# A change to a kernel

A Trainium2 kernel in Tile. Each change is traced through the code before it is run; then its result is given, and at the end why.

## The inputs

From the reference program:

~~~python
D_MODEL = 1024
BATCH = 1
SEQ = 1024
DEPTH = 1
CHUNK = 64
Q_BLOCK = 128
SB_HEADS = 16
SB_HEAD_DIM = D_MODEL // SB_HEADS
SB_WIDTH = SB_HEADS * SB_HEAD_DIM
CONV_WIDTH = D_MODEL
CONV_K = 3
N_BRANCH = 2
FFN_HIDDEN = -(-8 * D_MODEL // (3 * 256)) * 256
IN_WIDTH = 3 * SB_WIDTH + 3 * CONV_WIDTH + N_BRANCH * D_MODEL
EPS = 1e-6
kernel_name = "stickbreak_shortconv_griffin_adaln_block"
_drawn_inputs = setup_inputs
def setup_inputs(seed: int = 0) -> dict:
    key = jax.random.key(seed)
    ks = jax.random.split(key, 18)
    f32 = jnp.float32
    def nrm(k, shape, fan_in):
        return jax.random.normal(k, shape, f32) * (fan_in ** -0.5)
    def gain(k, shape):
        return 1.0 + 0.02 * jax.random.normal(k, shape, f32)
    return {
        "x": jax.random.normal(ks[0], (BATCH, SEQ, D_MODEL), f32),
        "c": jax.random.normal(ks[1], (BATCH, D_MODEL), f32),
        "ada_w": nrm(ks[2], (DEPTH, D_MODEL, 6 * D_MODEL), D_MODEL),
        "ada_b": 0.02 * jax.random.normal(ks[3], (DEPTH, 6 * D_MODEL), f32),
        "ln1_g": gain(ks[4], (DEPTH, D_MODEL)),
        "w_in": nrm(ks[5], (DEPTH, D_MODEL, IN_WIDTH), D_MODEL),
        "q_norm_g": gain(ks[6], (DEPTH, SB_HEAD_DIM)),
        "k_norm_g": gain(ks[7], (DEPTH, SB_HEAD_DIM)),
        "conv_w": nrm(ks[8], (DEPTH, CONV_K, CONV_WIDTH), CONV_K),
        "w_branch_a": nrm(ks[9], (DEPTH, SB_WIDTH, D_MODEL), SB_WIDTH),
        "w_branch_b": nrm(ks[10], (DEPTH, CONV_WIDTH, D_MODEL), CONV_WIDTH),
        "w_out": nrm(ks[11], (DEPTH, D_MODEL, D_MODEL), D_MODEL),
        "ln2_g": gain(ks[12], (DEPTH, D_MODEL)),
        "w_ffn_gate": nrm(ks[13], (DEPTH, D_MODEL, FFN_HIDDEN), D_MODEL),
        "w_ffn_up": nrm(ks[14], (DEPTH, D_MODEL, FFN_HIDDEN), D_MODEL),
        "w_ffn_down": nrm(ks[15], (DEPTH, FFN_HIDDEN, D_MODEL), FFN_HIDDEN),
    }
def setup_inputs(seed=0):
    import zlib
    import numpy as np
    out = dict(_drawn_inputs(seed))
    spreads = {}
    factors = {'ln1_g': 2.738, 'q_norm_g': 8.0, 'k_norm_g': 8.0, 'ln2_g': 5.273}
    for name, (base, spread) in spreads.items():
        noise = np.random.default_rng([zlib.crc32(name.encode()), seed]).standard_normal(out[name].shape)
        drawn = base * np.exp(spread * noise) if base else spread * noise
        out[name] = __import__('jax').numpy.asarray(drawn.astype(out[name].dtype))
    for name, factor in factors.items():
        out[name] = (out[name] * factor).astype(out[name].dtype)
    return out
~~~

## The kernel

This version passes the check below. Parts that the changes do not touch are left out, as marked.

~~~python
from contextlib import ExitStack
import numpy as np
import concourse.bass as bass
import concourse.tile as tile
from concourse import mybir
from concourse.masks import make_identity
F32 = mybir.dt.float32
F32R = mybir.dt.float32r
AF = mybir.ActivationFunctionType
ALU = mybir.AluOpType
AX = mybir.AxisListType
PSUM = bass.MemoryType.PSUM
DRAM = bass.MemoryType.DRAM
P = 128
T = 1024
D = 1024
KT = D // P
H = 16
# ... lines 19 to 23 left out
def block_kernel(tc, x, x_t, cols, ada_1, ada_2, ada_row, w_q, w_kv, w_v1, w_cg, w_a, w_b, w_o, w_g, w_u, w_d, out):
    nc = tc.nc
    st = ExitStack()
    const = st.enter_context(tc.tile_pool(name="const", bufs=1, reuse_waits="tile"))
    bigp = st.enter_context(tc.tile_pool(name="bigp", bufs=1, reuse_waits="tile"))
    drp = st.enter_context(tc.tile_pool(name="drp", bufs=1, space=DRAM))
    uid = [0]
    def nm(s):
        uid[0] += 1
        return f"{s}_{uid[0]}"
    def big():
        return bigp.tile([P, KT, 512], F32R, tag="big", bufs=4, name=nm("big"))
    wps = [None, 0]
    def open_w(name, n):
        es = ExitStack()
        wps[:] = [es.enter_context(tc.tile_pool(name=name, bufs=1, reuse_waits="tile")), n]
        return es
    def load_w(src):
        wp, bufs = wps
        raw = gw.tile([P, 1024], F32, tag="raw", bufs=GR, name=nm("raw"))
        nc.sync.dma_start(raw, src)
        hi = wp.tile([P, 1024], F32R, tag="whi", bufs=bufs, name=nm("whi"))
        lo = wp.tile([P, 1024], F32R, tag="wlo", bufs=bufs, name=nm("wlo"))
        nc.scalar.activation(hi, raw, AF.Copy)
        nc.vector.tensor_tensor(out=lo, in0=raw, in1=hi.bitcast(F32), op=ALU.subtract)
        return hi, lo
    d_q = [drp.tile([KT, P, T], F32, name=f"d_q{e}") for e in range(2)]
    d_k = [drp.tile([KT, P, T], F32, name=f"d_k{e}") for e in range(2)]
    d_v = [drp.tile([T + 1, n], F32, name=f"d_v{n}_{e}") for e, n in enumerate((512, 256, 256))]
    d_yb = [[drp.tile([P, KT, 512], F32, name=f"d_yb{e}{n}") for n in range(2)] for e in range(2)]
    d_ya = [drp.tile([P, KT, 512], F32, name=f"d_ya{n}") for n in range(2)]
    d_sga = drp.tile([KT, P, T], F32, name="d_sga")
# ... lines 56 to 63 stand in the diff
    make_identity(nc, ident)
    mk = const.tile([P, D], F32, name="mk")
    nc.gpsimd.memset(mk, 0.0)
    nc.gpsimd.affine_select(out=mk[:, D - P:], in_=mk[:, D - P:], compare_op=ALU.is_ge, fill=1.0, base=-1,
                            pattern=[[-1, P]], channel_multiplier=1)
    one = const.tile([P, 1], F32, name="one")
    nc.vector.memset(one, 1.0)
    nc.scalar.activation(one, one, AF.Sigmoid)
    sel0 = const.tile([P, 30], F32, name="sel0")
    nc.vector.memset(sel0, 0.0)
    nc.vector.memset(sel0[:DH, 14:15], 1.0)
    nc.vector.memset(sel0[DH:, 15:16], 1.0)
    sel = const.tile([P, 30], F32R, name="sel")
    nc.scalar.activation(sel, sel0, AF.Copy)
    nhalf = const.tile([P, 8], F32, name="nhalf")
    nc.vector.memset(nhalf, -0.5)
    cst = const.tile([P, 98], F32, name="cst")
    nc.scalar.dma_start(cst, cols)
    ct, ln1, ln2 = cst[:, 0:8], cst[:, 8:16], cst[:, 16:24]
    acol = cst[:, 24:56].rearrange("p (m k) -> p m k", m=4)
    cw = cst[:, 56:80].rearrange("p (k t) -> p k t", k=8)
    qgc, kgc = cst[:, 80:81], cst[:, 81:82]
# ... lines 86 to 91 stand in the diff
    def rstd_of(ss, scale, pool, w, r=None, eng=nc.gpsimd):
        m = pool.tile([P, 8], F32, tag="rs_m", bufs=3, name=nm("rs_m"))
        if r is None:
            r = pool.tile([P, 8], F32, tag="rs_r", bufs=3, name=nm("rs_r"))[:, :w]
        eng.tensor_scalar(out=m[:, :w], in0=ss, scalar1=scale, scalar2=EPS, op0=ALU.mult, op1=ALU.add)
        nc.gpsimd.tensor_tensor(out=r, in0=m[:, :w], in1=nhalf[:, :w], op=ALU.pow)
        return r
    def half_prod(ps, w, fh, fl):
        wh = w[0].rearrange("p (k m) -> p k m", k=4)
        wl = w[1].rearrange("p (k m) -> p k m", k=4)
        for k in range(4):
            nc.tensor.matmul(ps, wh[:, k, :], fh[:, k, :], start=(k == 0), stop=False)
            nc.tensor.matmul(ps, wh[:, k, :], fl[:, k, :], start=False, stop=False)
            nc.tensor.matmul(ps, wl[:, k, :], fh[:, k, :], start=False, stop=(k == 3))
    def tt(eng, out, a, b, op):
        eng.tensor_tensor(out=out, in0=a, in1=b, op=op)
    psA = ExitStack()
    pps = psA.enter_context(tc.tile_pool(name="psA", bufs=1, space=PSUM, reuse_waits="tile"))
    def ps_pj():
        return pps.tile([P, 512], F32, tag="pj", bufs=6, name=nm("pj"))
    def ps_tr():
        return pps.tile([P, 512], F32, tag="tr", bufs=2, name=nm("tr"))
    md = ps_pj()
    GR, NG, GS, GS2 = 2, 2, 4, 3
    gws = ExitStack()
    gw = gws.enter_context(tc.tile_pool(name="wpl", bufs=1, reuse_waits="tile"))
# ... lines 118 to 128 left out
    xp = sx.enter_context(tc.tile_pool(name="phx", bufs=1, side="right", reuse_waits="tile"))
    sa_ = ExitStack()
    adp = sa_.enter_context(tc.tile_pool(name="adp", bufs=1, side="right", reuse_waits="tile"))
    i0 = len(nc.cur_bb.bb.instructions)
    s1 = ExitStack()
    sp = s1.enter_context(tc.tile_pool(name="start", bufs=1, reuse_waits="tile"))
    xts = xp.tile([P, KT, T], F32, name="xts")
    def xt(k, n=None):
        ns = slice(0, T) if n is None else slice(n * 512, n * 512 + 512)
        return xts[:, k, ns]
    xqs = [bigp.tile([P, 4, D], F32, tag="big", bufs=4, name=nm("xq")) for n in range(2)]
# ... lines 140 to 155 left out
    def load_wq(qt):
        wp, bufs = wps
        raw = gw.tile([P, 1024], F32, tag="raw", bufs=GR, name=nm("raw"))
        nc.sync.dma_start(raw, w_kv[qt // 4, qt % 4])
        hi = wp.tile([P, 1024], F32R, tag="whi", bufs=bufs, name=nm("whi"))
        lo = wp.tile([P, 1024], F32R, tag="wlo", bufs=bufs, name=nm("wlo"))
# ... lines 162 to 164 left out
    def split_hi(k):
        cs = slice(k % 2 * 512, k % 2 * 512 + 512)
        nc.scalar.activation(wq[k // 2][0][:, cs], wraw[k // 2][:, cs], AF.Copy)
    def split_lo(k):
        cs = slice(k % 2 * 512, k % 2 * 512 + 512)
        hi, lo = wq[k // 2]
        nc.vector.tensor_tensor(out=lo[:, cs], in0=wraw[k // 2][:, cs], in1=hi[:, cs].bitcast(F32), op=ALU.subtract)
    def split_w(q):
        hi, lo = wq[q]
# ... lines 174 to 212 left out
    def norm_x(k, *n):
        src = xt(k, *n)
        nc.vector.scalar_tensor_tensor(out=src, in0=src, scalar=a1[:, k:k + 1],
                                       in1=rsp[n[0]] if n else rs, op0=ALU.mult, op1=ALU.mult)
    def make_hi(k, n):
        src = xt(k, n)
        nc.scalar.activation(hh[n][:, k, :], src, AF.Identity, bias=mod[:, 0, k:k + 1])
    def make_lo(k, n):
        src = xt(k, n)
        nc.vector.scalar_tensor_tensor(out=hl[n][:, k, :], in0=src, scalar=mod[:, 0, k:k + 1],
                                       in1=hh[n][:, k, :].bitcast(F32), op0=ALU.add, op1=ALU.subtract)
    def mm_tok(ps, i, w, k0, k1, parts=(0, 1, 2)):
        n, t0 = i // 4, (i % 4) * P
        for k in range(k0, k1):
            wh = w[k // 2][0][:, (k % 2) * 512:(k % 2) * 512 + 512]
            wl = w[k // 2][1][:, (k % 2) * 512:(k % 2) * 512 + 512]
            sh = hh[n][:, k, t0:t0 + P]
            sl = hl[n][:, k, t0:t0 + P]
# ... lines 231 to 278 left out
    s2 = ExitStack()
    ap = s2.enter_context(tc.tile_pool(name="pha", bufs=1, reuse_waits="tile"))
    s2b = ExitStack()
    mp = s2b.enter_context(tc.tile_pool(name="phm", bufs=1, side="right", reuse_waits="tile"))
# ... lines 283 to 309 left out
    def finish_k(ps, i, ch):
        sq = gw.tile([P, 512], F32, tag="wlo", bufs=GS, name=nm("qsq"))
        nc.scalar.activation(sq, ps, AF.Square)
        ss = ap.tile([P, 8], F32, tag="qss", bufs=3, name=nm("qss"))
# ... lines 314 to 320 left out
        tr = ps_tr()
# ... lines 322 to 324 left out
        hi, lo = hl_[:, 0], hl_[:, 1]
        nc.scalar.activation(hi, tr, AF.Identity, scale=kgc)
# ... lines 327 to 337 left out
    tails = []
# ... lines 339 to 369 left out
    ftp = ftx.enter_context(tc.tile_pool(name="phft", bufs=1, side="right", reuse_waits="tile"))
# ... lines 371 to 375 left out
    def g_raw(src):
        raw = gw.tile([P, 1024], F32, tag="raw", bufs=GR, name=nm("raw"))
        last_raw[0] = nc.sync.dma_start(raw, src)
        return raw
    last_raw = [None]
    split_at = [gw]
    def g_split(src):
        split_at.append(split_at.pop(0))
        hi, lo = (split_at[0].tile([P, 512], F32R, tag=t_, bufs=GS if split_at[0] is gw else GS2, name=nm(t_))
# ... lines 385 to 390 left out
        ps = g_bank()
# ... lines 392 to 397 left out
    pre = {}
    def first_two(g):
        sec, j = gates[g]
        raw = g_raw(w_of(sec, j))
        return g_prod(g_split(raw[:, :512]), 0), g_prod(g_split(raw[:, 512:]), 1)
    for g in range(NG):
        pre[g] = first_two(g)
# ... lines 405 to 407 left out
    def two_raw(g):
        sec, j = gates[g]
        return g_raw(w_of(sec, j)), g_raw(w_of(sec, j + 4))
    s2.close()
    sw.close()
    sg_ = ExitStack()
    gp = sg_.enter_context(tc.tile_pool(name="phg1", bufs=1, reuse_waits="tile"))
    split_at.append(gp)
# ... lines 416 to 419 left out
    def g_big():
        return gp.tile([P, T + 2], F32, tag="uu", bufs=2, name=nm("uu"))
    def mods_later():
        csb, cab = g_big()[:, :D], gp.tile([P, D], F32, tag="tr", bufs=2, name=nm("cab"))
        nad = 0
        nc.scalar.dma_start(cab, ada_row[0:1, :].broadcast_to([P, D]))
        nc.scalar.activation(csb, cab, AF.Sigmoid)
        tt(nc.vector, cab, cab, csb, ALU.mult)
        yield
        for q, sec in enumerate(SECS):
            ms = gp.tile([P, 8], F32, tag="msum", bufs=2, name=nm("msum"))
            for k in range(KT):
                tag = ("uu", "sq", "uu", "sq", "tr")[nad % 5]
                ad = g_big()[:, :D] if tag == "uu" else gp.tile([P, D], F32, tag=tag, bufs=2, name=nm("ad"))
                nad += 1
                nc.scalar.dma_start(ad, ada_2[q, k])
                nc.vector.tensor_tensor_reduce(out=ad, in0=ad, in1=cab, scale=1.0, scalar=0.0, op0=ALU.mult,
                                               op1=ALU.add, accum_out=ms[:, k:k + 1])
# ... lines 438 to 456 stand in the diff
    ml = mods_later()
    uu = []
    nss = [0, 0]
    ccs = {}
    def g_tile():
        return gp.tile([P, 512], F32, tag="t", bufs=2, name=nm("gt"))
    def put_q(c, m, n):
        sq2, hl_ = (gp.tile([P, 2, 512], F32R, tag=t_, bufs=2, name=nm("gt")) for t_ in ("sq", "tr"))
        hi, lo, sh, sl = hl_[:, 0], hl_[:, 1], sq2[:, 0], sq2[:, 1]
        nc.scalar.activation(hi, c, AF.Identity, scale=qgc)
        nc.vector.scalar_tensor_tensor(out=lo, in0=c, scalar=qgc, in1=hi.bitcast(F32), op0=ALU.mult, op1=ALU.subtract)
        nc.scalar.activation(c, c, AF.Square)
        nc.scalar.activation(sh, c, AF.Copy)
        tt(nc.vector, sl, c, sh.bitcast(F32), ALU.subtract)
        for e, t in ((0, hi), (1, lo)):
            nc.scalar.dma_start(d_q[e][m, :, n * 512:(n + 1) * 512], t.bitcast(F32))
        pmm.append((m, n, sh, sl))
    def sum_q(m, n, *sq):
        for t in sq:
            nc.tensor.matmul(ssq[n], sel[:, 14 - 2 * m:30 - 2 * m], t, start=(nss[n] == 0), stop=(nss[n] == 15))
            nss[n] += 1
    def end_q():
        ss = [g_tile()[:H] for n in range(2)]
        for n in range(2):
            nc.scalar.activation(ss[n], ssq[n], AF.Copy)
        yield
        tr = g_bank()
        for i in range(8):
            nc.tensor.transpose(tr[:, i * H:(i + 1) * H], ss[i // 4][:, i % 4 * P:(i % 4 + 1) * P], ident[:H, :H])
        ms = gp.tile([P, 8, H], F32, name="ms16")
# ... lines 487 to 516 left out
    for g, (sec, j) in enumerate(gates):
        raw, raw2 = raws
        p1, p2 = pre[g] if g in pre else (g_prod(g_split(raw[:, :512]), 0), g_prod(g_split(raw[:, 512:]), 1))
        a11, a12, a21, a22 = raw[:, :512], raw[:, 512:], raw2[:, :512], raw2[:, 512:]
        s1, s2_, s3, s4 = (gp.tile([P, 512], F32, tag=f"ws{q}", bufs=1, name=nm("ws")) for q in range(4))
# ... lines 522 to 527 left out
        c11, c21, c12, c22 = (gp.tile([P, 512], F32, tag=f"c{q}", bufs=2, name=nm("c")) for q in range(4))
# ... lines 529 to 552 left out
        p6 = g_prod(g_split(s2_), 5)
# ... lines 554 to 584 left out
    pps = psB.enter_context(tc.tile_pool(name="psB", bufs=1, space=PSUM, reuse_waits="tile"))
    fpool = ExitStack()
    fp = fpool.enter_context(tc.tile_pool(name="phf", bufs=1, reuse_waits="tile"))
    fqpool = ExitStack()
    ptp = fqpool.enter_context(tc.tile_pool(name="php", bufs=1, side="right", reuse_waits="tile"))
    fq = fqpool.enter_context(tc.tile_pool(name="phg", bufs=1, side="right", reuse_waits="tile"))
    s3 = ExitStack()
    bp = s3.enter_context(tc.tile_pool(name="phb", bufs=1, reuse_waits="tile"))
    NPT = 5
    pts = [ptp.tile([P, D], F32, name=f"pt{j}") for j in range(NPT)]
    def att_load(h):
        pr, e0 = h // 2, (h % 2) * DH
        sqt = bp.tile([P, T], F32R, tag="sq", bufs=2, name=nm("sqt"))
# ... lines 598 to 604 left out
        if h % 2 == 0:
            d, c0 = (d_v[0], pr * P) if h < 8 else (d_v[1 + (h - 8) // 4], pr % 2 * P)
# ... lines 607 to 611 left out
    def att_dv(h):
# ... lines 613 to 616 left out
        vt = vts[h] = bp.tile([P, KT, P], F32R, tag="vt", bufs=2, name=nm("vt"))
# ... lines 618 to 624 left out
    def turn_vlast(e, vl):
        tr = pps.tile([P, 512], F32, tag="tr", bufs=NTR, name=nm("tr"))
# ... lines 627 to 656 left out
    def att_trans(h, i):
        pt, off = ptof.pop((h, i)), D - (i + 1) * P
        for b0 in range(0, i + 1, 4):
            nb = min(4, i + 1 - b0)
            key = (h, i // 2, b0 // 4)
            if key not in ats:
                ats[key] = (bp.tile([P, 4, 256], F32R, tag="ath", bufs=3, name=nm("ath")),
                            bp.tile([P, 4, 256], F32R, tag="atl", bufs=3, name=nm("atl")))
            th, tl = ats[key]
            tr = pps.tile([P, 512], F32, tag="tr", bufs=NTR, name=nm("tr"))
            for j in range(nb):
                nc.tensor.transpose(tr[:, j * P:(j + 1) * P], pt[:, off + (b0 + j) * P:off + (b0 + j + 1) * P], ident)
            c0 = (i % 2) * P
            src = tr[:, :nb * P].rearrange("p (j t) -> p j t", t=P)
# ... lines 671 to 674 left out
    def att_av(h, g):
        pr, e0 = h // 2, (h % 2) * DH
        vt = vts[h]
        o = pps.tile([P, 256], F32, tag="o", bufs=1, name=nm("o"))
        for j in range(2 * g + 2):
            c0 = P if j == 2 * g + 1 else 0
# ... lines 681 to 685 left out
        for e in range(2):
            nc.scalar.activation(tmp[:, e * P:(e + 1) * P], o[:DH, e * P:(e + 1) * P], AF.Identity,
                                 bias=vlast[:, h, 2 * g + e:2 * g + e + 1])
        nc.vector.tensor_tensor(out=yv, in0=o[DH:], in1=tmp, op=ALU.add)
        hf, c0 = g // 2, (g % 2) * 256
        nc.sync.dma_start(d_ya[hf][e0:e0 + DH, pr, c0:c0 + 256], yv)
        yield (2 * g + 2) * 0.22
    NZ, NTR, NPJ, DAV, KQ = 2, 3, 2, 3, 2
# ... lines 694 to 719 left out
    def load_ch(src):
        raw = g_raw(src)
        return g_split(raw[:, :512]), g_split(raw[:, 512:])
    def mm_ch(ps, w, ah, al, k0=0, k1=KT):
        for k in range(k0, k1):
            wh, wl = (v[:, (k % 4) * P:(k % 4 + 1) * P] for v in w[k // 4])
            rh_, rl_ = (a[k] if isinstance(a, list) else a[:, k, :] for a in (ah, al))
            nc.tensor.matmul(ps, wh, rh_, start=(k == 0), stop=False)
            nc.tensor.matmul(ps, wh, rl_, start=False, stop=False)
            nc.tensor.matmul(ps, wl, rh_, start=False, stop=(k == KT - 1))
    def fillers():
        for e in range(2):
            w = []
            for j in range(2):
                with tc.issue_after(lastld[0].ins) if e else ExitStack():
                    raw = g_raw(w_v1[e, j])
                w += [g_split(raw[:, :512]), g_split(raw[:, 512:])]
            for i in range(8):
                n, t0 = i // 4, (i % 4) * P
                ps = ps_f()[:, :256]
                for k in range(KT):
                    if k == 4:
                        yield 1.3
                    wh, wl = (v[:, (k % 2) * 256:(k % 2) * 256 + 256] for v in w[k // 2])
                    sh, sl = hh[n][:, k, t0:t0 + P], hl[n][:, k, t0:t0 + P]
# ... lines 745 to 813 left out
    while True:
        with tc.high_priority():
            ca_ = next(at_, None)
        if ca_ is None:
            break
        ta += ca_
        with tc.issue_after(lastz[0].ins):
            fill(min(ta * ratio, FILL - TAIL))
    fill(FILL - TAIL)
    with tc.issue_after(lastav[0].ins):
# ... lines 824 to 843 stand in the diff
    for n in range(2):
        for k in range(KT):
            yr = fp.tile([P, 512], F32, tag="yr", bufs=2, name=nm("yr"))
            nc.sync.dma_start(yr, d_ya[n][:, k, :])
            tag, bufs = slots[n * KT + k]
            ya2 = bp.tile([P, 2, 512], F32R, tag=tag, bufs=bufs, name=nm("ya"))
            h_, l_ = ya2[:, 0], ya2[:, 1]
            nc.scalar.activation(h_, yr, AF.Copy)
            tt(nc.vector, l_, yr, h_.bitcast(F32), ALU.subtract)
            yah[n][k], yal[n][k] = h_, l_
# ... lines 854 to 860 stand in the diff
            nc.sync.dma_start(sa, d_sga[m, :, n * 512:(n + 1) * 512])
            mb = fp.tile([P, 512], F32, tag="st", bufs=3, name=nm("mb"))
            nc.sync.dma_start(mb, d_mb[m, :, n * 512:(n + 1) * 512])
            ps = ps_f()
            mm_ch(ps, w, yah[n], yal[n])
            nc.vector.tensor_tensor(out=sa, in0=ps, in1=sa, op=ALU.mult)
            nc.vector.tensor_tensor(out=sa, in0=sa, in1=mb, op=ALU.add)
            if m == 0:
                mh[n] = big()
                mlo[n] = big()
            nc.scalar.activation(mh[n][:, m, :], sa, AF.Copy)
            nc.vector.tensor_tensor(out=mlo[n][:, m, :], in0=sa, in1=mh[n][:, m, :].bitcast(F32), op=ALU.subtract)
    s3.close()
    fpool.close()
    gws.close()
    psB.close()
    psD = ExitStack()
    pps = psD.enter_context(tc.tile_pool(name="psD", bufs=1, space=PSUM, reuse_waits="tile"))
    sw = ExitStack()
# ... lines 880 to 885 stand in the diff
        raw = wp.tile([P, 1024], F32, tag="raw", bufs=3, name=nm("raw"))
        nc.sync.dma_start(raw, src)
        return raw
    def split(src):
        hi = wp.tile([P, 512], F32R, tag="whi", bufs=9, name=nm("whi"))
        lo = wp.tile([P, 512], F32R, tag="wlo", bufs=9, name=nm("wlo"))
# ... lines 892 to 1006 stand in the diff
    th, tl = big(), big()
    rh[4], rh[5], rl[4], rl[5] = th[:, 4:8], th[:, 0:4], tl[:, 4:8], tl[:, 0:4]
# ... lines 1009 to 1034 stand in the diff
        p7 = bank()
        prod(p7, split(s3), 6)
        tt(nc.vector, c22, p7, c12, ALU.add)
        tt(nc.vector, c21, p7, c21, ALU.add)
        p3 = bank()
        prod(p3, split(s4), 2)
        tt(nc.vector, c12, p3, c12, ALU.add)
        p4 = bank()
        prod(p4, split(a22), 3)
        tt(nc.vector, c21, p4, c21, ALU.add)
        return c11, c12, c21, c22
    d_f = {(q, j): drp.tile([P, 1024], F32, name=f"d_f{q}_{j}") for q in range(7) for j in range(NJ)}
    def put_f(q, j, src):
        fs = cp.tile([P, 2, 512], F32R, tag="fs", bufs=3, name=nm("fs"))
        nc.scalar.activation(fs[:, 0], src, AF.Copy)
        tt(nc.vector, fs[:, 1], src, fs[:, 0].bitcast(F32), ALU.subtract)
        (nc.gpsimd if j == NJ - 1 else nc.scalar).dma_start(d_f[q, j], fs.rearrange("p a t -> p (a t)").bitcast(F32))
    for j in range(NJ):
        gate = strassen(j, 0, w_g)
        for o in gate:
            nc.scalar.activation(o, o, AF.Silu)
        up = strassen(j, 1, w_u)
        f11, f12, f21, f22 = gate
        for o, u in zip(gate, up):
            tt(nc.vector, o, u, o, ALU.mult)
        feng = nc.vector if j == NJ - 1 else nc.gpsimd
        put_f(0, j, f11)
        put_f(1, j, f21)
        fa, fb = ct("fa", 1), ct("fb", 1)
        tt(feng, fa, f12, f22, ALU.add)
        tt(feng, fb, fa, f11, ALU.subtract)
        put_f(5, j, fb)
        put_f(4, j, fa)
        tt(feng, fb, f21, fb, ALU.subtract)
        tt(feng, fa, f11, f12, ALU.subtract)
        put_f(6, j, fa)
# ... lines 1071 to 1076 stand in the diff
    wd = [bigp.tile([P, 4, 1024], F32, tag="big", bufs=4, name=nm("wd")) for n in range(4)]
    wd = [w_[:, n, :] for w_ in wd for n in range(4)] + [e2.tile([P, 1024], F32, name=nm("wdx")) for n in range(2 * NJ - 16)]
    def get_f(q, j):
        f = e2.tile([P, 2, 512], F32R, tag="f", bufs=6, name=nm("f"))
        last_f[0] = nc.sync.dma_start(f.rearrange("p a t -> p (a t)").bitcast(F32), d_f[q, j])
        return f
    last_f = [None]
    ftiles = {}
    def load_wd(ht, ch):
        cs = slice(ch * 512, ch * 512 + 512)
        nc.sync.dma_start(wd[ht][:, cs], w_d[ht * P:(ht + 1) * P, cs])
    for ht in range(NJ):
# ... lines 1089 to 1105 stand in the diff
            f = ftiles.pop((q, j)) if (q, j) in ftiles else get_f(q, j)
            if q in (1, 2, 5):
                with tc.issue_after(last_f[0].ins):
                    load_wd(j if q == 5 else NJ + j, 0 if q == 1 else 1)
            w = split(rhs(j))
            if last and j >= NJ - 4:
                held.append((j, f, w))
                continue
            for t in ts:
                mm(t, j, f, w)
        for t in ts:
# ... lines 1117 to 1140 stand in the diff
        finish(pb[t], u2t[t], 0, t, 0)
    def r_t2(j):
        t2 = e2.tile([P, 512], F32, tag="t2", bufs=2, name=nm("t2"))
        tt(nc.vector, R1[j][:, c1], R1[j][:, c1], R0[j][:, c1], ALU.subtract)
        tt(nc.vector, t2, R1[j][:, c1], R0[j][:, c0], ALU.add)
        return t2
    def r_t1(j):
        tt(nc.vector, R0[j][:, c1], R0[j][:, c1], R0[j][:, c0], ALU.subtract)
        return R0[j][:, c1]
    def r_t3(j):
        tt(nc.vector, R0[j][:, c0], R0[j][:, c0], R1[j][:, c1], ALU.add)
        return R1[j][:, c1]
    def r_t4(j):
        tt(nc.vector, R1[j][:, c0], R1[j][:, c0], R0[j][:, c0], ALU.subtract)
        return R1[j][:, c0]
    p3 = [e2.tile([P, 512], F32, name=f"p3{t}") for t in range(4)]
    pa = [bank() for t in range(4)]
    down(pa, 2, lambda j: R1[j][:, c1])
    for t in range(4):
        nc.scalar.activation(p3[t], pa[t], AF.Copy)
    pb = [bank() for t in range(4)]
    down(pb, 5, r_t2)
    for t in range(4):
        tt(nc.vector, u2t[t], pb[t], u2t[t], ALU.add)
    pa = [bank() for t in range(4)]
    down(pa, 4, r_t1)
    for t in range(4):
        tt(nc.vector, vt[t], pa[t], u2t[t], ALU.add)
        finish(p3[t], vt[t], 0, t, 1)
    pb = [bank() for t in range(4)]
    down(pb, 6, r_t3)
    for t in range(4):
        finish(pb[t], vt[t], 1, t, 1)
        tt(nc.vector, u2t[t], pb[t], u2t[t], ALU.add)
    pa = [bank() for t in range(4)]
    pa = {t: b for t, b in zip((0, 1, 2, 3, 7), pa + [bank()])}
# ... lines 1177 to 1192 stand in the diff
    st.close()
def kernel(x, c, ada_w, ada_b, ln1_g, w_in, q_norm_g, k_norm_g, conv_w,
           w_branch_a, w_branch_b, w_out, ln2_g, w_ffn_gate, w_ffn_up, w_ffn_down):
    import concourse.bacc as bacc
    from concourse.bass_utils import run_bass_kernel_spmd
    def cc(a):
        return np.ascontiguousarray(np.asarray(a))
    def tcols(w):
        return cc(np.asarray(w).reshape(KT, P, -1, P).transpose(2, 1, 0, 3).reshape(-1, P, KT * P))
    def rows(w):
        return cc(np.asarray(w).reshape(4, 2, P, -1, 512).transpose(3, 0, 2, 1, 4).reshape(-1, 4, P, 1024))
    wi = np.asarray(w_in)[0]
    aw = np.asarray(ada_w)[0].reshape(KT, P, 6, KT, P)
    ab = np.asarray(ada_b)[0].reshape(6, D)
    col = lambda v: cc(np.asarray(v).reshape(KT, P).T)
    consts = np.concatenate([
        col(np.asarray(c)[0]), col(np.asarray(ln1_g)[0]), col(np.asarray(ln2_g)[0]),
        ab[[0, 1, 3, 4]].reshape(4 * KT, P).T,
        np.asarray(conv_w)[0].reshape(3, KT, P).transpose(2, 1, 0).reshape(P, 3 * KT),
        np.tile(np.asarray(q_norm_g)[0], 2).reshape(P, 1), np.tile(np.asarray(k_norm_g)[0], 2).reshape(P, 1),
        ab[[2, 5]].reshape(2 * KT, P).T], axis=1)
    arrays = {
        "cols": cc(consts),
        "x": cc(np.asarray(x)[0]),
        "x_t": cc(np.asarray(x)[0].T.reshape(KT, P, T)),
        "ada_1": cc(aw[:, :, :2].transpose(3, 4, 2, 0, 1).reshape(KT, P, 2, D)),
        "ada_2": cc(aw[:, :, SECS].transpose(2, 3, 4, 0, 1).reshape(4, KT, P, D)),
        "ada_row": cc(np.asarray(c)),
        "w_q": tcols(wi[:, :D]),
        "w_kv": rows(np.concatenate([wi[:, 2 * D:2 * D + 512], wi[:, D:2 * D]], axis=1)),
        "w_v1": cc(wi[:, 2 * D + 512:3 * D].reshape(2, 4, P, 2, 256).transpose(3, 0, 2, 1, 4).reshape(2, 2, P, 1024)),
# ... lines 1224 to 1230 stand in the diff
    }
    nc = bacc.Bacc("TRN2", target_bir_lowering=False, num_devices=1)
# ... lines 1233 to 1240 stand in the diff
~~~

## The check

Each version is built for the chip and then run in the instruction-level simulator with its race detector on. The run must end, and the outputs must be finite and agree with the reference within bounds. A version can fail by a data race, a semaphore race, a deadlock, NaN or inf, wrong values, a read of memory that it has not written, or a refusal by the build. The simulator fills memory that was never written with NaN and refuses most reads of bytes that still belong to an earlier tile. Tile gives a tile its slot at its first write; tiles of one tag take their slots in the order in which the code first writes them, while other ready work may be reordered; a deadlock over slots is found when the kernel is built. The race detector takes semaphore waits and drains, with what follows from them, as order. Queue order serves between TensorE's matmuls and transposes, except in the row-tile case below; on another engine it does not order a compute instruction's write after an earlier compute instruction's read, whatever the distance. It also counts as data races, when nothing orders them, two engines on one PSUM bank and 32-partition quadrant, reads included; two matmuls from different row tiles of one tiling mode into one bank and quadrant; and two Pool instructions in which different Q7 cores both read or both write the same 16 partitions, the cores being counted from each operand's start partition. A wait on an engine's compute instruction covers its earlier compute instructions. Most reads of SBUF or PSUM bytes last written under another tensor's name are refused, padding included.

## Change 1, to the kernel above

~~~diff
--- before.py
+++ after.py
@@ -56,8 +56,7 @@
     d_sgb = drp.tile([KT, P, T], F32, name="d_sgb")
     d_y = drp.tile([KT, P, T], F32, name="d_y")
     d_mb = drp.tile([KT, P, T], F32, name="d_mb")
-    d_g = [drp.tile([P, D], F32, name=f"d_g{e}") for e in range(2)]
-    d_x1 = drp.tile([KT, P, D], F32, name="d_x1")
+    d_x1 = drp.tile([KT, P, T], F32, name="d_x1")
     d_t = {q: drp.tile([P, 2, 4, 512], F32, name=f"d_t{q}") for q in (6, 3, 5, 4)}
     d_h = [drp.tile([P, 4, 512], F32, name=f"d_h{e}") for e in range(2)]
     ident = const.tile([P, P], F32, name="dm")
@@ -86,6 +85,9 @@
     gcol = cst[:, 82:98].rearrange("p (m k) -> p m k", m=2)
     nc.vector.tensor_scalar(out=qgc, in0=qgc, scalar1=0.125, scalar2=None, op0=ALU.mult)
     mod = const.tile([P, 4, 8], F32, name="mod")
+    gmod = const.tile([P, 2, 8], F32, name="gmod")
+    onec = const.tile([P, 1], F32, name="onec")
+    nc.vector.memset(onec, 1.0)
     rqs = ExitStack()
     rqp = rqs.enter_context(tc.tile_pool(name="rqp", bufs=1, side="right", reuse_waits="tile"))
     rq = rqp.tile([P, 2, 8, H], F32, name="rq")
@@ -438,19 +440,8 @@
                 yield
             if sec in (3, 4):
                 tt(nc.vector, mod[:, sec - 1], ms, acol[:, sec - 1], ALU.add)
-                continue
-            e = 0 if sec == 2 else 1
-            tt(nc.vector, ms, ms, gcol[:, e], ALU.add)
-            yield
-            gb_ = g_big()[:, :D]
-            for n in range(2):
-                ps = g_ss()
-                for i in range(4):
-                    nc.tensor.matmul(ps[:, i * P:(i + 1) * P], ms[:, 4 * n + i:4 * n + i + 1].broadcast_to([P, P]), ident,
-                                     start=True, stop=True)
-                nc.scalar.activation(gb_[:, n * 512:(n + 1) * 512], ps, AF.Copy)
-            nc.scalar.dma_start(d_g[e], gb_)
-            yield
+            else:
+                tt(nc.vector, gmod[:, sec // 3], ms, gcol[:, sec // 3], ALU.add)
     def g_ss():
         return ps_tr()
     ssq = [g_ss()[:H] for n in range(2)]
@@ -824,20 +815,24 @@
         for _ in fl:
             pass
     fqpool.close()
+    rqs.close()
+    scp = ExitStack()
+    cpa = scp.enter_context(tc.tile_pool(name="phca", bufs=1, side="right", reuse_waits="tile"))
     swx = ExitStack()
     wx = swx.enter_context(tc.tile_pool(name="wpx", bufs=1, side="right", reuse_waits="tile"))
-    w_pre = []
-    def preload_wo():
-        for j in range(2):
-            raw = wx.tile([P, 1024], F32, tag="raw", bufs=1, name=nm("raw"))
-            cn = 1024 - 512 * j
-            nc.sync.dma_start(raw[:, :cn], w_o[0, j, :, :cn])
-            for k in range(2 - j):
-                hi = wx.tile([P, 512], F32R, tag="whi", bufs=3, name=nm("whi"))
-                lo = wx.tile([P, 512], F32R, tag="wlo", bufs=3, name=nm("wlo"))
-                nc.scalar.activation(hi, raw[:, k * 512:(k + 1) * 512], AF.Copy)
-                nc.vector.tensor_tensor(out=lo, in0=raw[:, k * 512:(k + 1) * 512], in1=hi.bitcast(F32), op=ALU.subtract)
-                w_pre.append((hi, lo))
+    wo = []
+    def load_wo(m):
+        raw = wx.tile([P, 1024], F32, tag="raw", bufs=2, name=nm("raw"))
+        nc.sync.dma_start(raw, w_o[m])
+        return raw
+    def split_wo(raw, pool, bufs):
+        for c in range(2):
+            hi = pool.tile([P, 512], F32R, tag="whi", bufs=bufs, name=nm("whi"))
+            lo = pool.tile([P, 512], F32R, tag="wlo", bufs=bufs, name=nm("wlo"))
+            src = raw[:, c * 512:(c + 1) * 512]
+            nc.scalar.activation(hi, src, AF.Copy)
+            tt(nc.vector, lo, src, hi.bitcast(F32), ALU.subtract)
+            wo.append((hi, lo))
     slots = [("va", 1), ("vb", 1), ("skl", 2), ("sq", 2), ("skh", 2), ("vt", 2), ("skl", 2), ("sq", 2), ("skh", 2),
              ("ath", 3), ("atl", 3), ("ath", 3), ("atl", 3), ("ath", 3), ("atl", 3), ("vt", 2)]
     yah, yal = ([[None] * KT for n in range(2)] for e in range(2))
@@ -854,7 +849,7 @@
     mh, mlo = [None] * 2, [None] * 2
     for m in range(KT):
         if m == KT - 1:
-            preload_wo()
+            split_wo(load_wo(0), wx, 2)
         w = load_ch(w_a[m])
         for n in range(2):
             sa = fp.tile([P, 512], F32, tag="sgi", bufs=2, name=nm("sgi"))
@@ -880,6 +875,8 @@
     wp = sw.enter_context(tc.tile_pool(name="wpd", bufs=1, reuse_waits="tile"))
     s6 = ExitStack()
     dp = s6.enter_context(tc.tile_pool(name="phd", bufs=1, reuse_waits="tile"))
+    s5 = ExitStack()
+    hp = s5.enter_context(tc.tile_pool(name="phh", bufs=1, side="right", reuse_waits="tile"))
     def bank():
         return pps.tile([P, 512], F32, tag="e", bufs=8, name=nm("e"))
     def load_raw(src):
@@ -892,115 +889,88 @@
         nc.scalar.activation(hi, src, AF.Copy)
         nc.vector.tensor_tensor(out=lo, in0=src, in1=hi.bitcast(F32), op=ALU.subtract)
         return hi, lo
-    g1b = dp.tile([P, D], F32, name="g1b")
-    nc.scalar.dma_start(g1b, d_g[0])
+    def tail_raw(m):
+        raw = wp.tile([P, 1024], F32, tag="raw", bufs=3, name=nm("raw"))
+        nc.sync.dma_start(raw, w_o[m])
+        return raw
     a2 = const.tile([P, 8], F32, name="a2")
     nc.vector.scalar_tensor_tensor(out=a2, in0=mod[:, 3, :], scalar=1.0, in1=ln2, op0=ALU.add, op1=ALU.mult)
-    def split_big(dh, dl, src):
-        for k in range(0, src.shape[1], 2):
-            nc.scalar.activation(dh[:, k:k + 2], src[:, k:k + 2], AF.Copy)
-            tt(nc.vector, dl[:, k:k + 2], src[:, k:k + 2], dh[:, k:k + 2].bitcast(F32), ALU.subtract)
-    def norm2_tail(i, xn):
-        n, t0 = i // 4, (i % 4) * P
-        for g in range(2):
-            tr = bank()
-            for j in range(4):
-                nc.tensor.transpose(tr[:, j * P:(j + 1) * P], xn[:, (4 * g + j) * P:(4 * g + j + 1) * P], ident)
-            for j in range(4):
-                k = 4 * g + j
-                o, s = h2b[g][n][:, j, t0:t0 + P], tr[:, j * P:(j + 1) * P]
-                if j % 2:
-                    nc.vector.tensor_scalar(out=o, in0=s, scalar1=a2[:, k:k + 1], scalar2=mod[:, 2, k:k + 1],
-                                            op0=ALU.mult, op1=ALU.add)
-                else:
-                    nc.scalar.activation(o, s, AF.Identity, scale=a2[:, k:k + 1], bias=mod[:, 2, k:k + 1])
-        if n:
-            b = lambda e, m: h2b[e][m][:, :, t0:t0 + P]
-            nc.gpsimd.tensor_tensor(out=b(0, 1), in0=b(0, 1), in1=b(0, 0), op=ALU.subtract)
-            nc.gpsimd.tensor_tensor(out=t2f[:, :, t0:t0 + P], in0=b(1, 1), in1=b(0, 1), op=ALU.subtract)
-    tails = []
-    for ch in range(2):
-        w = [] if ch else list(w_pre)
-        for j in range(len(w) // 2, 4):
-            raw = load_raw(w_o[ch, j])
-            w += [split(raw[:, c * 512:(c + 1) * 512]) for c in range(len(w) % 2, 2)]
-        if ch == 1:
-            swx.close()
-            rqs.close()
-            s5 = ExitStack()
-            hp = s5.enter_context(tc.tile_pool(name="phh", bufs=1, side="right", reuse_waits="tile"))
-            h2t = {q: hp.tile([P, 4, 512], F32, name=f"h2b{q}") for q in ("01", "11", "t2", "00", "10")}
-            h2b = [[h2t[f"{e}{n}"] for n in range(2)] for e in range(2)]
-            t2f = h2t["t2"]
-        cs = slice(ch * 512, ch * 512 + 512)
-        for i in range(8):
-            n, t0 = i // 4, (i % 4) * P
-            xi = dp.tile([P, 512], F32, tag="xr", bufs=3, name=nm("xr"))
-            nc.scalar.dma_start(xi, x[i * P:(i + 1) * P, cs])
-            ps = bank()
-            for k in range(KT):
-                nc.tensor.matmul(ps, mh[n][:, k, t0:t0 + P], w[k][0], start=(k == 0), stop=False)
-                nc.tensor.matmul(ps, mh[n][:, k, t0:t0 + P], w[k][1], start=False, stop=False)
-                nc.tensor.matmul(ps, mlo[n][:, k, t0:t0 + P], w[k][0], start=False, stop=(k == KT - 1))
-            tm = dp.tile([P, 512], F32, tag="tm", bufs=2, name=nm("tm"))
-            nc.vector.tensor_tensor(out=tm, in0=ps, in1=g1b[:, cs], op=ALU.mult)
-            if ch == 0:
-                nc.vector.tensor_tensor(out=tm, in0=tm, in1=xi, op=ALU.add)
-                nc.scalar.dma_start(d_x1[i, :, cs], tm)
-                continue
-            x1 = dp.tile([P, D], F32, tag="x1", bufs=2, name=nm("x1"))
-            nc.scalar.dma_start(x1[:, :512], d_x1[i, :, :512])
-            nc.vector.tensor_tensor(out=x1[:, cs], in0=tm, in1=xi, op=ALU.add)
-            nc.scalar.dma_start(d_x1[i, :, cs], x1[:, cs])
-            ss = dp.tile([P, 1], F32, tag="ss", bufs=3, name=nm("ss"))
-            xn = dp.tile([P, D], F32, tag="xn", bufs=2, name=nm("xn"))
-            nc.scalar.activation(xn, x1, AF.Square, accum_out=ss)
-            r = rstd_of(ss, 1.0 / D, dp, 1)
-            nc.scalar.activation(xn, x1, AF.Copy, scale=r[:, 0:1])
-            if tails:
-                norm2_tail(*tails.pop())
-            tails.append((i, xn))
-            if i == 4:
-                bh, bl = big(), big()
-            if i == 5:
-                for e in range(2):
-                    split_big(bh[:, 4 * e:4 * e + 4], bl[:, 4 * e:4 * e + 4], h2b[e][0])
+    dsh2 = const.tile([P, 4], F32, name="dsh2")
+    tt(nc.vector, dsh2, mod[:, 2, 4:8], mod[:, 2, 0:4], ALU.subtract)
+    xb = [[hp.tile([P, 4, 512], F32, name=f"xb{e}{n}") for n in range(2)] for e in range(2)]
+    acc = [None, None]
+    def wo_tile(m, n):
+        xi = dp.tile([P, 512], F32, tag="xr", bufs=2, name=nm("xr"))
+        ns = slice(n * 512, n * 512 + 512)
+        nc.scalar.dma_start(xi, x_t[m, :, ns])
+        ps = bank()
+        mm_ch(ps, wo[2 * m:2 * m + 2], mh[n], mlo[n])
+        x1 = xb[m // 4][n][:, m % 4, :]
+        nc.vector.scalar_tensor_tensor(out=x1, in0=ps, scalar=gmod[:, 0, m:m + 1], in1=xi, op0=ALU.mult, op1=ALU.add)
+        nc.scalar.dma_start(d_x1[m, :, ns], x1)
+        if m == 0:
+            acc[n] = dp.tile([P, 512], F32, tag="acc", bufs=2, name=nm("acc"))
+            nc.scalar.activation(acc[n], x1, AF.Square)
+            return
+        sq = dp.tile([P, 512], F32, tag="sq", bufs=2, name=nm("sq"))
+        nc.scalar.activation(sq, x1, AF.Square)
+        if m < KT - 1:
+            tt(nc.gpsimd, acc[n], acc[n], sq, ALU.add)
+            return
+        ss = bank()
+        for i in range(4):
+            nc.tensor.matmul(ss[:, i:i + 1], acc[n][:, i * P:(i + 1) * P], onec, start=True, stop=False)
+            nc.tensor.matmul(ss[:, i:i + 1], sq[:, i * P:(i + 1) * P], onec, start=False, stop=True)
+        r = rstd_of(ss[:, :4], 1.0 / D, dp, 4, eng=nc.vector)
+        rb = bank()
+        for i in range(4):
+            nc.tensor.matmul(rb[:, i * P:(i + 1) * P], r[:, i:i + 1].broadcast_to([P, P]), ident, start=True, stop=True)
+        return rb
+    def norm2(m, n, rb):
+        x1 = xb[m // 4][n][:, m % 4, :]
+        nc.vector.scalar_tensor_tensor(out=x1, in0=x1, scalar=a2[:, m:m + 1], in1=rb, op0=ALU.mult, op1=ALU.mult)
+        return x1
+    def split_b(hi, lo, m, x1):
+        nc.scalar.activation(hi, x1, AF.Identity, bias=mod[:, 2, m:m + 1])
+        nc.vector.scalar_tensor_tensor(out=lo, in0=x1, scalar=mod[:, 2, m:m + 1], in1=hi.bitcast(F32), op0=ALU.add,
+                                       op1=ALU.subtract)
+    for m in range(KT):
+        if m:
+            if m < 7:
+                raw = tail_raw(m)
+                wo += [split(raw[:, c * 512:(c + 1) * 512]) for c in range(2)] if m < 5 else []
+                if m >= 5:
+                    split_wo(raw, dp, 6)
+            else:
+                split_wo(tail_raw(m), dp, 6)
+        rb = wo_tile(m, 0)
+    bh, bl = big(), big()
     rh = [bh[:, 0:4], bh[:, 4:8], None, None, None, None, None]
     rl = [bl[:, 0:4], bl[:, 4:8], None, None, None, None, None]
     NJ = NH // 2
     def prod(ps, w, q):
         half_prod(ps, w, rh[q], rl[q])
-    pre = {}
-    for key, src in (((0, 0), w_g), ((0, 1), w_u), ((1, 0), w_g)):
-        raw = load_raw(src[key[0]])
-        ps = bank()
-        prod(ps, split(raw[:, :512]), 0)
-        p2 = bank()
+    def load_pair(j, src):
+        return load_raw(src[j]), load_raw(src[j + NJ])
+    for m in range(KT):
+        rb1 = wo_tile(m, 1)
+        split_b(bh[:, m], bl[:, m], m, norm2(m, 0, rb))
+    PRE = [(0, 0), (0, 1), (1, 0)]
+    held, pre = {}, {}
+    def ctile(tag, pool=None):
+        return (pool or cp).tile([P, 512], F32, tag=tag, bufs=1, name=nm(tag))
+    for g, (j, e) in enumerate(PRE):
+        raw = load_raw((w_g, w_u)[e][j])
+        p1, p2 = bank(), bank()
+        prod(p1, split(raw[:, :512]), 0)
         prod(p2, split(raw[:, 512:]), 1)
-        if tails:
-            norm2_tail(*tails.pop())
-        pre[key] = (ps, p2)
-    def wsum(j, e, src, eng):
-        raw = load_raw(src[j])
-        a11, a12 = raw[:, :512], raw[:, 512:]
-        if (j, e) in pre:
-            p1, p2 = pre[j, e]
+        if g < 2:
+            c11, c21 = ctile(f"c0{e}", cpa), ctile(f"c1{e}", cpa)
+            nc.scalar.activation(c21, p1, AF.Copy)
+            tt(nc.vector, c11, p2, c21, ALU.add)
+            pre[j, e] = (c11, c21)
         else:
-            p1, p2 = bank(), bank()
-            prod(p1, split(a11), 0)
-            prod(p2, split(a12), 1)
-        raw2 = load_raw(src[j + NJ])
-        a21, a22 = raw2[:, :512], raw2[:, 512:]
-        if (j, e) == (0, 0):
-            s1, s2, s3, s4 = a21, wp.tile([P, 512], F32, name="s2"), a11, a12
-        else:
-            s1, s2, s3, s4 = (cp.tile([P, 512], F32, tag=f"ws{q}", bufs=1, name=nm("ws")) for q in range(4))
-        tt(eng, s3, a11, a21, ALU.subtract)
-        tt(eng, s2, a22, s3, ALU.subtract)
-        tt(eng, s1, a21, a22, ALU.add)
-        tt(eng, s4, a12, s2, ALU.subtract)
-        return p1, p2, s1, s2, s3, s4, a22
-    first = wsum(0, 0, w_g, nc.vector)
+            pre[j, e] = (p1, p2)
     s6.close()
     s6 = ExitStack()
     ep = s6.enter_context(tc.tile_pool(name="phe", bufs=1, reuse_waits="tile"))
@@ -1009,26 +979,58 @@
     for q in (6, 2, 3):
         rh[q] = ep.tile([P, 4, 512], F32R, name=f"rh{q}")
         rl[q] = ep.tile([P, 4, 512], F32R, name=f"rl{q}")
-    split_big(rh[5], rl[5], t2f)
-    split_big(rh[4], rl[4], h2b[0][1])
-    nc.gpsimd.tensor_tensor(out=h2b[0][0], in0=t2f, in1=h2b[0][0], op=ALU.subtract)
-    split_big(rh[2], rl[2], h2b[1][1])
-    split_big(rh[6], rl[6], h2b[0][0])
-    nc.vector.tensor_tensor(out=h2b[1][0], in0=h2b[1][0], in1=t2f, op=ALU.subtract)
-    split_big(rh[3], rl[3], h2b[1][0])
+    def split_f(q, j, x1):
+        nc.scalar.activation(rh[q][:, j], x1, AF.Copy)
+        tt(nc.vector, rl[q][:, j], x1, rh[q][:, j].bitcast(F32), ALU.subtract)
+    for j in range(4):
+        split_b(rh[2][:, j], rl[2][:, j], 4 + j, norm2(4 + j, 1, rb1))
+    stt = nc.vector.scalar_tensor_tensor
+    xs = lambda e, n, j: xb[e][n][:, j]
+    for j in range(4):
+        b01 = norm2(j, 1, rb1)
+        stt(out=xs(1, 1, j), in0=xs(1, 1, j), scalar=dsh2[:, j:j + 1], in1=b01, op0=ALU.add, op1=ALU.subtract)
+        tt(nc.gpsimd, b01, b01, xs(0, 0, j), ALU.subtract)
+        stt(out=xs(0, 0, j), in0=xs(0, 0, j), scalar=mod[:, 2, j:j + 1], in1=xs(1, 1, j), op0=ALU.add, op1=ALU.add)
+        split_f(5, j, xs(0, 0, j))
+    for j in range(4):
+        split_f(4, j, xs(0, 1, j))
+    for j in range(4):
+        split_f(6, j, xs(1, 1, j))
+    for j in range(4):
+        stt(out=xs(1, 0, j), in0=xs(1, 0, j), scalar=mod[:, 2, 4 + j:5 + j], in1=xs(0, 0, j), op0=ALU.add, op1=ALU.subtract)
+        split_f(3, j, xs(1, 0, j))
     s5.close()
+    swx.close()
     s7 = ExitStack()
     cp = s7.enter_context(tc.tile_pool(name="phc2", bufs=1, side="right", reuse_waits="tile"))
     def ct(tag, bufs):
         return cp.tile([P, 512], F32, tag=tag, bufs=bufs, name=nm(tag))
     def strassen(j, e, src):
-        p1, p2, s1, s2, s3, s4, a22 = first if (j, e) == (0, 0) else wsum(j, e, src, nc.gpsimd)
-        c11, c21, c12, c22 = (ct(f"c{q}{e}", 1) for q in range(4))
-        nc.scalar.activation(c11, p1, AF.Copy)
+        raw = load_raw(src[j])
+        a11, a12 = raw[:, :512], raw[:, 512:]
+        if (j, e) in pre and j == 0:
+            c11, c21 = pre[j, e]
+        else:
+            if (j, e) in pre:
+                p1, p2 = pre[j, e]
+            else:
+                p1, p2 = bank(), bank()
+                prod(p1, split(a11), 0)
+                prod(p2, split(a12), 1)
+            c11, c21 = (ctile(f"c{q}{e}", cpa) for q in range(2))
+            nc.scalar.activation(c21, p1, AF.Copy)
+            tt(nc.vector, c11, p2, c21, ALU.add)
+        raw2 = load_raw(src[j + NJ])
+        a21, a22 = raw2[:, :512], raw2[:, 512:]
+        s1, s2, s3, s4 = (ct(f"ws{q}", 1) for q in range(4))
+        tt(nc.gpsimd, s3, a11, a21, ALU.subtract)
+        tt(nc.gpsimd, s2, a22, s3, ALU.subtract)
+        tt(nc.gpsimd, s1, a21, a22, ALU.add)
+        tt(nc.gpsimd, s4, a12, s2, ALU.subtract)
+        c12, c22 = ct(f"c2{e}", 1), ct(f"c3{e}", 1)
         p6 = bank()
         prod(p6, split(s2), 5)
-        tt(nc.vector, c21, p6, c11, ALU.add)
-        tt(nc.vector, c11, p2, c11, ALU.add)
+        tt(nc.vector, c21, p6, c21, ALU.add)
         p5 = bank()
         prod(p5, split(s1), 4)
         tt(nc.vector, c12, p5, c21, ALU.add)
@@ -1071,6 +1073,7 @@
         put_f(2, j, fb)
         put_f(3, j, f22)
     s7.close()
+    scp.close()
     s6.close()
     s8 = ExitStack()
     e2 = s8.enter_context(tc.tile_pool(name="phe2", bufs=1, reuse_waits="tile"))
@@ -1089,17 +1092,16 @@
         load_wd(ht, 0)
         if ht < 7:
             ftiles[0, ht] = get_f(0, ht)
-    g2b = e2.tile([P, D], F32, name="g2b")
     u2t = [e2.tile([P, 512], F32, name=f"u2t{t}") for t in range(4)]
     vt = [e2.tile([P, 512], F32, name=f"vt{t}") for t in range(4)]
     def down(ps, q, rhs, last=False):
         def mm(t, j, f, w):
-            sh, sl = f[:, 0, t % 4 * P:(t % 4 + 1) * P], f[:, 1, t % 4 * P:(t % 4 + 1) * P]
             c = slice(0, 512) if len(ps) == 4 or t < 3 else slice(t // 4 * 256, t // 4 * 256 + 256)
             o = ps[t][:, :c.stop - c.start]
-            nc.tensor.matmul(o, sh, w[0][:, c], start=(j == 0), stop=False)
-            nc.tensor.matmul(o, sh, w[1][:, c], start=False, stop=False)
-            nc.tensor.matmul(o, sl, w[0][:, c], start=False, stop=(j == NJ - 1))
+            wh, wl = (v[:, t % 4 * P:(t % 4 + 1) * P] for v in w)
+            nc.tensor.matmul(o, wh, f[:, 0, c], start=(j == 0), stop=False)
+            nc.tensor.matmul(o, wh, f[:, 1, c], start=False, stop=False)
+            nc.tensor.matmul(o, wl, f[:, 0, c], start=False, stop=(j == NJ - 1))
         ts = range(4) if len(ps) == 4 else (0, 1, 2, 3, 7)
         held = []
         for j in range(NJ):
@@ -1117,24 +1119,21 @@
             for j, f, w in held:
                 mm(t, j, f, w)
     def finish(src, add, n, t, ch):
-        cs = slice(ch * 512, ch * 512 + 512)
-        i = 4 * n + t
+        ns = slice(n * 512, n * 512 + 512)
+        i = 4 * ch + t
         xo = e2.tile([P, 512], F32, tag="xo", bufs=2, name=nm("xo"))
         with tc.issue_after(last_f[0].ins):
-            nc.sync.dma_start(xo, d_x1[i, :, cs])
+            nc.sync.dma_start(xo, d_x1[i, :, ns])
         o = e2.tile([P, 512], F32, tag="o", bufs=2, name=nm("o"))
         tt(nc.vector, o, src, add, ALU.add)
-        tt(nc.vector, o, o, g2b[:, cs], ALU.mult)
-        tt(nc.gpsimd, o, o, xo, ALU.add)
-        nc.sync.dma_start(out[i * P:(i + 1) * P, cs], o)
+        nc.vector.scalar_tensor_tensor(out=o, in0=o, scalar=gmod[:, 1, i:i + 1], in1=xo, op0=ALU.mult, op1=ALU.add)
+        nc.sync.dma_start(out[i * P:(i + 1) * P, ns], o)
     R0, R1 = wd[:NJ], wd[NJ:]
     c0, c1 = slice(0, 512), slice(512, 1024)
     pa = [bank() for t in range(4)]
     down(pa, 0, lambda j: R0[j][:, c0])
     for t in range(4):
         nc.scalar.activation(u2t[t], pa[t], AF.Copy)
-    with tc.issue_after(last_f[0].ins):
-        nc.sync.dma_start(g2b, d_g[1])
     pb = [bank() for t in range(4)]
     down(pb, 1, lambda j: R1[j][:, c0])
     for t in range(4):
@@ -1177,16 +1176,15 @@
     for t in range(4):
         xo = e2.tile([P, 512], F32, tag="xo", bufs=2, name=nm("xo"))
         with tc.issue_after(last_f[0].ins):
-            nc.sync.dma_start(xo, d_x1[4 + t, :, :512])
-        tt(nc.gpsimd, u2t[t], u2t[t], g2b[:, :512], ALU.mult)
-        tt(nc.gpsimd, u2t[t], u2t[t], xo, ALU.add)
+            nc.sync.dma_start(xo, d_x1[t, :, 512:])
+        nc.vector.scalar_tensor_tensor(out=u2t[t], in0=u2t[t], scalar=gmod[:, 1, t:t + 1], in1=xo, op0=ALU.mult, op1=ALU.add)
     down(pa, 3, r_t4, last=True)
     for t in range(4):
         for e, c, ps in ((nc.sync, slice(0, 256), pa[3]), (nc.scalar, slice(256, 512), pa[7])) if t == 3 else (
                 (nc.sync, slice(0, 512), pa[t]),):
-            tt(nc.vector, vt[t][:, c], ps[:, :c.stop - c.start], g2b[:, c], ALU.mult)
-            tt(nc.vector, vt[t][:, c], vt[t][:, c], u2t[t][:, c], ALU.add)
-            e.dma_start(out[(4 + t) * P:(5 + t) * P, c], vt[t][:, c])
+            nc.vector.scalar_tensor_tensor(out=vt[t][:, c], in0=ps[:, :c.stop - c.start], scalar=gmod[:, 1, t:t + 1],
+                                           in1=u2t[t][:, c], op0=ALU.mult, op1=ALU.add)
+            e.dma_start(out[t * P:(t + 1) * P, 512 + c.start:512 + c.stop], vt[t][:, c])
     s8.close()
     sw.close()
     psD.close()
@@ -1224,7 +1222,7 @@
         "w_cg": tcols(wi[:, 3 * D:]).reshape(5, KT, P, 1024),
         "w_a": tcols(np.asarray(w_branch_a)[0]),
         "w_b": tcols(np.asarray(w_branch_b)[0]),
-        "w_o": rows(np.asarray(w_out)[0]),
+        "w_o": tcols(np.asarray(w_out)[0]),
         "w_g": tcols(np.asarray(w_ffn_gate)[0]),
         "w_u": tcols(np.asarray(w_ffn_up)[0]),
         "w_d": cc(np.asarray(w_ffn_down)[0]),
@@ -1233,8 +1231,8 @@
     aps = {}
     for n, a in arrays.items():
         aps[n] = nc.dram_tensor(n, a.shape, mybir.dt.from_np(a.dtype), kind="ExternalInput").ap()
-    aps["out"] = nc.dram_tensor("out", (T, D), F32, kind="ExternalOutput").ap()
+    aps["out"] = nc.dram_tensor("out", (D, T), F32, kind="ExternalOutput").ap()
     with tile.TileContext(nc, schedule_with_timeline_sim=True) as tc:
         block_kernel(tc, **aps)
     r = run_bass_kernel_spmd(nc, [arrays], core_ids=[0])
-    return r.results[0]["out"].reshape(1, T, D)
+    return r.results[0]["out"].T.reshape(1, T, D)
~~~

### Trace

**Step 1. The hunks in order.**
- DRAM: `d_g` goes. `d_x1` becomes `[KT, P, T]`, channel-major.
- Const: new `gmod` [P,2,8] and `onec` [P,1], and later `dsh2` [P,4].
- `mods_later`: the gate broadcast (matmuls, `gb_`, DMA to `d_g`) becomes one add into `gmod`, and two yields go.
- After attention: `rqs` closes earlier. Right-side pool `cpa` opens below `wx`. `preload_wo` becomes `load_wo`/`split_wo`, with `wx` tags raw 2, whi 2, wlo 2.
- Norm phase: `hp` opens on the right at its start with four `xb` tiles. `wo_tile` computes channels by tokens. `dp` gets tags xr, acc, sq, whi 6, wlo 6.
- Pre-products: c0/c1 for j = 0 go into `cpa`.
- After `ep` opens: the Strassen operands are built from `xb`. Then `s5.close()`, `swx.close()`, and `scp.close()` after `s7`.
- Down projection: operands swapped, gate taken as a column scalar, output `(D, T)`, host transpose, `w_o` packed by `tcols`.

**Step 2. Gate columns.** `tt(nc.vector, gmod[:, sec // 3], ms, gcol[:, sec // 3], ALU.add)`: sec 2 gives row 0 and sec 5 gives row 1. The host packs `ab[[2, 5]]` in that order, and `ms[:, k]` holds channel k*128+p, as the column scalar needs. The code that drives `ml` is partly left out. The old `mod[:, 3]` read already needed the generator to have finished sec 4.

**Step 3. The product.** `wo[2 * m:2 * m + 2]` goes to `mm_ch`, which takes `w[k // 4]` and column block k % 4. With `tcols`, raw column k*128+c holds W[k*128+p, m*128+c]. For m=0, k=5 that is the second pair, block 1, which is right. The output is [128 channels, 512 tokens] in one bank, and `x_t[m, :, ns]` has that layout.

**Step 4. Do the wo tiles outlive their slots?** All 16 pairs must last until the n=1 loop. m=0 puts 2 in `wx` (2 slots). m=1..4 put 8 in `wp` (9 slots). m=5..7 put 6 in `dp` (6 slots). No tag wraps before the second use. The first pre-product needs two `wp` slots: one is free, and the other frees after `wo_tile(1, 1)`, which is earlier in program order. There is no cycle here.

**Step 5. Row statistics.** `ss[:, i:i+1]` takes the acc product with start, then the sq product without start, for i=0..3. The Trainium skill's PSUM page says that `first_mm` clears bits over the bank but not data. Column i-1 is already complete when column i starts, so its sum stays, and TensorE queue order holds the sequence. `r[:, i:i+1].broadcast_to([P, P])` against `ident` gives out[m, n] = r[n], so `rb` carries the token scale on every partition. `rstd_of(..., eng=nc.vector)` keeps Pool off PSUM: its `pow` reads only `m` and `nhalf`. `norm2` has one PSUM tensor input, `rb`, which VectorE may take.

**Step 6. PSUM slots.** Tag e has 8. The n=0 loop holds one bank at a time, and at m=7 also `ss` and `rb`. `rb` and `rb1` last to their final `norm2`. The (1, 0) pair stays until `strassen(1, 0)`. The largest count that follows is below 8 at any needed allocation.

**Step 7. Operand algebra.** The old values were h01-h00, t2 = h11-h01+h00, t2-h00 and h10-t2. In the new code `xs(1,1) + dsh2 - b01` is h11-h01, equal to t2-h00, and feeds `split_f(6)`. `b01 - xs(0,0)` is h01-h00, since the shift cancels, and feeds 4. `xs(0,0) + shift + xs(1,1)` is t2 and feeds 5. `xs(1,0) + shift - xs(0,0)` is h10-t2 and feeds 3. `split_b(rh[2]...)` reads h11 before `xs(1,1)` is overwritten. In `strassen`, c21 = p1 and c11 = p1+p2, then c21 += p6, the same sums as before.

**Step 8. Which pools are open together when `ep` opens?** The order is `cpa`, `wx`, `hp` on the right; then `s6.close()`; then `ep` on the left; and only much later `s5.close()`, `swx.close()`. So `wx` is still open under `hp` while `ep` exists. The old text ran `swx.close()` before it opened `hp`. This calls for a byte count per partition.
- `bigp`: 4 × 16384 = 65536.
- const, printed tiles rounded to 32 B: ident 512, mk 4096, one 32, sel0 128, sel 128, nhalf 32, cst 416, mod 128, gmod 64, onec 32, a2 32, dsh2 32 = 5632.
- `wp`: raw 3 × 4096 = 12288, whi 9 × 2048 = 18432, wlo 18432; sum 49152.
- `ep`: rh and rl for q in (6, 2, 3), 6 × 8192 = 49152.
- `hp`: 4 × 8192 = 32768.
- `wx`: raw 2 × 4096, whi 2 × 2048, wlo 2 × 2048; sum 16384.
- `cpa`: c00, c10, c01, c11 at 2048; sum 8192.

The total is 65536 + 5632 + 49152 + 49152 + 32768 + 16384 + 8192 = 226816.

**Step 9. What is the limit?** The Trainium skill's SBUF page gives 224 KiB active less 16 KiB of descriptor scratch, about 208 KiB, or 212992. The sum is about 14,000 over. `load_wo` is called once, so the second raw slot of `wx` may never be taken; without those 4096 the sum is 222720, still about 9,900 over.

The passing code tests the method. At its `ep` stage it had 65536 + 5504 + 51200 (`wp` with `s2`) + 49152 + 40960 (five `h2b` tiles) = 212352. Its `phc2` stage had 40960 in place of `hp`, again 212352. Its last stage had `e2` at 90112 (f 24576, wdx 24576, u2t, vt and p3 at 8192 each, xo, o, t2 and g2b at 4096 each), again 212352. Three phases end a few hundred bytes below about 212,800, which fits that limit.

**Step 10. The other stages.** With `dp` (xr, acc, sq 12288, whi and wlo 24576, rs 192 = 37056) in place of `ep`, the sum is 214720, or 210624 with one `wx` raw slot. That is marginal and does not decide. At `phc2`, `cpa` 8192 and `cp` 32768 make the old 40960, and the sum is 210432. The final stage lost `g2b` and fits. Only the `ep` stage, with `wx` unclosed, is clearly over.

**Step 11. Down projection.** `wh` is now the 128-column weight block and `f[:, 0, c]` the 512 tokens. `finish` uses i = 4*ch+t and `gmod[:, 1, i]`, and the last block writes rows t*P, columns 512 onward, matching `(D, T)`. The new VectorE ops each take one PSUM tensor at most.

**Step 12. Weighing.** Arithmetic, slots and ordering close on the printed lines. The fault is space: `ep` needs 49152 bytes while `cpa`, `wx` and `hp` hold the right side, and the sum passes the limit by 9 KiB or more however the raw slot is counted. It would be met while the kernel is built, before any run. The remaining doubt is whether the builder could reclaim `wx` while it is open. The forecast is a refusal by the build for lack of SBUF.

Verdict before the run: the build refuses it (chance of passing: 14 in 100).

### Result

The version was refused by the build.

~~~text
ValueError: Not enough space for pool "phh" with 32 kb per partition, max_allocated=0 in MemoryType.SB. There was 30.09375 kb per partition left
  Pool allocated at kernel.py:879
  line 1236, in kernel: block_kernel(tc, **aps)
  line 1191, in block_kernel: st.close()
~~~

## Trying a fix

The build wants 32 KiB for "phh", the four `xb` tiles, and finds 30.09375 KiB, which is 1952 bytes short. Step 10 has the count: with `dp` at 37056 and both raw slots of `wx`, 214720 is about 1,900 over about 212,800. The few bytes left likely sit in left-out const tiles. The change sets this off by opening `hp` while `wx` (16384) and `cpa` (8192) are both open. A second overflow waits at `phe`, where `wx` still lies under `hp` (Steps 8 and 9). A repair can free `wx` before `hp` opens, yet keep the first `wo` pairs until `wo_tile(0, 1)`. The four `cpa` slots are idle until the pre-products that follow, so they can hold exactly those four tiles; shrinking `wx` alone would leave `phe` too large.

~~~diff
--- before.py
+++ after.py
@@ -823,11 +823,11 @@
     wo = []
     def load_wo(m):
-        raw = wx.tile([P, 1024], F32, tag="raw", bufs=2, name=nm("raw"))
+        raw = wx.tile([P, 1024], F32, tag="raw", bufs=1, name=nm("raw"))
         nc.sync.dma_start(raw, w_o[m])
         return raw
-    def split_wo(raw, pool, bufs):
+    def split_wo(raw, pool, bufs, tags=(("whi", "wlo"), ("whi", "wlo"))):
         for c in range(2):
-            hi = pool.tile([P, 512], F32R, tag="whi", bufs=bufs, name=nm("whi"))
-            lo = pool.tile([P, 512], F32R, tag="wlo", bufs=bufs, name=nm("wlo"))
+            hi = pool.tile([P, 512], F32R, tag=tags[c][0], bufs=bufs, name=nm("whi"))
+            lo = pool.tile([P, 512], F32R, tag=tags[c][1], bufs=bufs, name=nm("wlo"))
             src = raw[:, c * 512:(c + 1) * 512]
             nc.scalar.activation(hi, src, AF.Copy)
@@ -850,5 +850,5 @@
     for m in range(KT):
         if m == KT - 1:
-            split_wo(load_wo(0), wx, 2)
+            split_wo(load_wo(0), cpa, 1, (("c00", "c10"), ("c01", "c11")))
         w = load_ch(w_a[m])
         for n in range(2):
@@ -877,4 +877,5 @@
     dp = s6.enter_context(tc.tile_pool(name="phd", bufs=1, reuse_waits="tile"))
     s5 = ExitStack()
+    swx.close()
     hp = s5.enter_context(tc.tile_pool(name="phh", bufs=1, side="right", reuse_waits="tile"))
     def bank():
@@ -1001,5 +1002,4 @@
         split_f(3, j, xs(1, 0, j))
     s5.close()
-    swx.close()
     s7 = ExitStack()
     cp = s7.enter_context(tc.tile_pool(name="phc2", bufs=1, side="right", reuse_waits="tile"))
~~~

Without `wx`, the `phd` stage needs 198336 bytes and the `phe` stage 210432; adding the few unexplained bytes leaves `phe` about 2,300 bytes below about 212,800. The shared `cpa` slots pass to c00, c10, c01 and c11 only after `wo_tile(0, 1)`, which precedes the pre-products in program order, so no slot cycle arises. What remains is risk the build refusal hid: left-out users of the shortened `ml` generator, PSUM slots, or numerical and ordering faults in the new norm phase. Chance of passing: 77 in 100.

The patched version passed the check.

The pass confirms that the pools fit with `wx` closed before `hp` opens; the patched version was not run on a chip. The patch cures the fault. It gives up the second `raw` slot of `wx`, which the single call `load_wo(0)` did not need, and the separate slots of the first `wo` pairs: `c00` to `c11` now wait for `wo_tile(0, 1)`. Placing the few missing bytes in const remains a guess at left-out lines.

## Why change 1 failed

The deciding rule is that all pools open together, on both sides, must fit one partition, with every declared buffer of a tag counted whether or not the code takes it. The limit follows from the Trainium skill's SBUF page, the sizes from the printed tiles, and the refusal names `phh`, the pool at whose opening the sum first passes the limit. That unused buffers are counted is inferred from the reported room, as shown below.

Before the change, `swx.close()` and `rqs.close()` stood directly above the opening of `hp`, so neither `wx` nor `rqp` lay under it.

On a chip. The build refuses this version, so no program exists and nothing reaches a chip.

The trace in hindsight. The forecast of a refusal for lack of SBUF was right. Step 8 helped most, by noticing `wx` still open under `hp`, but the stage was wrong.

Step 10 is false in "That is marginal and does not decide": the `dp` stage is where the build stopped, and its 214720 was already over about 212,800. Step 10's "Only the `ep` stage" is therefore false too, and step 12, whose sum for `ep` is over the limit as it says, rests the refusal on a stage after the one where the build stopped. With `ep` in place of `dp`, the printed tiles would leave about 18,800 bytes for `phh`, far from the reported room.

Step 9's doubt about the second `raw` slot is likely settled: leaving it out misses the reported room by more than 4,000 bytes, counting it by less than 100.

By the printed sizes the `ep` stage would have overflowed next. In the patched version its printed sum is 210432, and the build accepts it.

To carry over. When a change opens a pool earlier or closes one later, add up all pools open together at each opening, beginning with the first, and count every declared buffer of a tag.
